# A change to a kernel

A Trainium2 kernel in raw Bass. Each change is traced through the code before it is run; then its result is given, and at the end why.

## The inputs

From the reference program:

~~~python
D_MODEL = 1024
BATCH = 1
SEQ = 256
DEPTH = 2
D_SSD = D_MODEL
SSD_HEADDIM = 64
SSD_HEADS = D_SSD // SSD_HEADDIM
SSD_GROUPS = 4
HEADS_PER_GROUP = SSD_HEADS // SSD_GROUPS
SSD_STATE = 128
CHUNK = 128
CONV_WIDTH = 3
CONV_XBC = D_SSD + 2 * SSD_GROUPS * SSD_STATE
D_SC = D_MODEL
SC_GROUPS = 16
D_MIX = D_SSD + D_SC
D_FF = ((8 * D_MODEL // 3 + 255) // 256) * 256
RMS_EPS = 1e-5
DT_MIN = 1e-3
DT_MAX = 1e-1
IN_COLS = D_SSD + CONV_XBC + 2 * SSD_HEADS + 3 * D_SC
SPLIT_POINTS = (D_SSD,
                D_SSD + CONV_XBC,
                D_SSD + CONV_XBC + SSD_HEADS,
                D_SSD + CONV_XBC + 2 * SSD_HEADS,
                D_SSD + CONV_XBC + 2 * SSD_HEADS + D_SC,
                D_SSD + CONV_XBC + 2 * SSD_HEADS + 2 * D_SC)
_first_inputs = first_inputs
_narrow_inputs = first_inputs
CONV_CH = D_MODEL // 2
CONV_WIDTH_2 = 31
DIFF_QK_DIM = 64
DIFF_V_DIM = 2 * DIFF_QK_DIM
DIFF_HEADS = D_MODEL // 256
MOBA_HEAD_DIM = 64
MOBA_TOPK = 3
def setup_inputs(seed=0):
    out = dict(first_inputs(seed))
    for name, value in second_inputs(seed + 1).items():
        if name != "x":
            out[name + "_2"] = value
    return out
def setup_inputs(seed=0):
    import zlib
    import numpy as np
    out = dict(_drawn_inputs(seed))
    spreads = {}
    factors = {'b_gate_2': 8.0,
     'conv_b_2': 8.0,
     'conv_ln_g_2': 199.419,
     'conv_ln_b_2': 200.0,
     'lam_q1_2': 6.345,
     'lam_k1_2': 8.0,
     'lam_q2_2': 7.489,
     'lam_k2_2': 200.0,
     'diff_subln_g_2': 200.0,
     'b_ff1_2': 7.892,
     'b_ff2_2': 2.874}
    for name, (base, spread) in spreads.items():
        noise = np.random.default_rng([zlib.crc32(name.encode()), seed]).standard_normal(out[name].shape)
        drawn = base * np.exp(spread * noise) if base else spread * noise
        out[name] = __import__('jax').numpy.asarray(drawn.astype(out[name].dtype))
    for name, factor in factors.items():
        out[name] = (out[name] * factor).astype(out[name].dtype)
    return out
~~~

## The kernel

This version passes the check below. Parts that the changes do not touch are left out, as marked.

~~~python
import math
from contextlib import ExitStack
import numpy as np
import concourse.bass as bass
from concourse import mybir
SEQ = 256
D = 1024
P = 128
DEPTH = 2
TOK = SEQ // P
EPS = 1e-5
HEADS = 16
# ... lines 13 to 15 left out
FF_TILES = D_FF // P
FF_PAIRS = FF_TILES // 2
# ... lines 18 to 38 left out
P2 = {}
# ... lines 40 to 42 left out
    P2[_name] = _at
# ... lines 44 to 53 left out
def constants():
# ... lines 55 to 57 left out
    low = i[:, None] >= i[None, :]
# ... lines 59 to 79 left out
class Chain:
    def __init__(self, engine, sem):
        self.engine, self.sem, self.n = engine, sem, 0
# ... lines 83 to 86 left out
    def sync(self, n=None):
        if self.n:
            self.engine.wait_ge(self.sem, self.n if n is None else n)
    def restart(self):
        self.sync()
        self.engine.sem_clear(self.sem)
        self.n = 0
# ... lines 94 to 132 left out
C1 = C1_FFN + 3 * FF_PAIRS
# ... lines 134 to 138 left out
U2_OUT = 28
U2_WO = U2_OUT + 12
U2_FF = U2_WO + 4
U2 = U2_FF + FF2_PAIRS
N_ROW_DMAS = 6
N_FFN_ROW_DMAS = 3 + 4
N_SECOND_ROW_DMAS = 11 + 1 + 1
P1_LATE = P1["ffn_w"]
TRANSPOSED = (0, 2, 1, 3, 4, 6, 5, 7)
RES_STEP, RES_COLS = 204, 208
CB2 = DEPTH * C1
UB2 = DEPTH * U1
DT_CHUNK = 1
PAIR_SLOTS = [12, 14, 16, 18, 20, 22, 24, 26]
GROUP_END = {PAIR_SLOTS[2 * g + 1]: g for g in range(GROUPS)}
ROW_SLOTS = [c - 2 for c in PAIR_SLOTS]
CONV_OPS = {4: 7, 5: 4, 6: 4, 7: 4, 8: 4, 9: 9, 10: 8, 11: 4, 12: 4, 13: 4, 14: 2, 15: 2, 16: 2, 17: 2, 18: 4, 19: 8, 20: 8,
            21: 10, 22: 8, 23: 8, 24: 4, 25: 5}
# ... lines 157 to 159 left out
def build(nc, a, consts, out):
    f32, f32r, bf16, i32 = mybir.dt.float32, mybir.dt.float32r, mybir.dt.bfloat16, mybir.dt.int32
    ALU, ACT, AX = mybir.AluOpType, mybir.ActivationFunctionType, mybir.AxisListType
    ds = bass.ds
    with ExitStack() as ctx:
# ... lines 165 to 172 left out
        nh, nl = inputs[:, :, 0, :], inputs[:, :, 1, :]
# ... lines 174 to 180 left out
        pall2 = sb("params_second", [P, DEPTH, NP2])
        pc1 = sb("params_first_layer", [P, NP1])
        pc2 = sb("params_second_layer", [P, NP2])
        in_cols = sb("input_norm_columns", [P, DEPTH, 2, 8])
        in_col = sb("input_norm_layer", [P, 2, 8])
# ... lines 186 to 190 left out
        tmp = [sb(f"pair{i}", [P, 2, SEQ]) for i in range(5)]
        small = sb("small", [P, 64])
# ... lines 193 to 199 left out
        with ExitStack() as c0:
            prow = sb("param_rows", [P, 16, P], c=c0)
            prow2 = sb("param_rows_second", [P, 4, P], c=c0)
# ... lines 203 to 234 left out
        acc = [ctx.enter_context(nc.psum_tensor(f"bank{i}", [P, 512], f32)) for i in range(4)]
        ring_banks = ctx.enter_context(nc.psum_tensor("ring_banks", [P, 4, 512], f32))
        ring = [ring_banks[:, i, :] for i in range(4)]
        def wide_bank(u, m):
            return ring[2 * (u % 2) + m]
# ... lines 240 to 246 left out
        rows2_loaded, lam_loaded, skip_loaded, skip_ready = sem("rows2_loaded"), sem("lam_loaded"), sem("skip_loaded"), sem("skip_ready")
        rows2_zero, lam_exp, rstd_ready, var_ready, root_ready, half_ready, n_first = sem("rows2_zero"), sem("lam_exp"), sem("rstd_ready"), sem("var_ready"), sem("root_ready"), sem("minus_half_ready"), sem("first_tokens_scaled")
# ... lines 249 to 251 left out
        act_chain, dve_chain = sem("act_chain"), sem("dve_chain")
        zero_ready, pt_ready, p_ready = sem("zero_ready"), sem("params_transposed"), sem("params_ready")
        h_added, ss_ready, first_squares = sem("h_added"), sem("squares_summed"), sem("first_squares")
        n_scaled, n_turned, n_fp, n_hi, n_ready = sem("n_scaled"), sem("n_turned"), sem("n_fp"), sem("n_hi"), sem("n_ready")
        out_mid, out_ready = sem("first_tokens_done"), sem("out_ready")
        in_col_ready = sem("in_col_ready")
# ... lines 258 to 270 left out
        fc_ready, prod_ready, hid_hi, hid_ready, acc_done = sem("fc_ready"), sem("prod_ready"), sem("hid_hi"), sem("hid_ready"), sem("acc_done")
        act_read, lam_done = sem("act_read"), sem("lam_done")
# ... lines 273 to 313 left out
        ident = K("ident")
# ... lines 315 to 432 left out
        def _(pe):
# ... lines 434 to 436 left out
            def low(c, cx, half):
                pe.wait_ge(w_ready, (cx + c) * 2 + (2 * RAW + 1 + half))
# ... lines 439 to 646 left out
            def keep_clock(n, b):
                for _ in range(n):
                    mm(b[:, :], zt[:, 0:P], zt[:, :], start=True, stop=True, skip_group_check=True)
            def turn_params():
# ... lines 651 to 653 left out
                last.then_inc(pt_ready, 1)
            def turned(r, with_params=False):
# ... lines 656 to 664 left out
                for b in range(4):
                    pe.wait_ge(n_scaled, r * 3 + min(b + 1, 3))
                    turn(1, 2 * b)
                    turn(1, 2 * b + 1).then_inc(n_turned, 1)
            pe.sem_inc(chunk_done, SPL)
            pe.wait_ge(zero_ready, 2)
            keep_clock(22, ring[3])
            pe.wait_ge(ident_loaded, 16)
            for l in range(DEPTH):
# ... lines 674 to 678 left out
                if l == 0:
# ... lines 680 to 682 left out
                    last.then_inc(pt_ready, 1)
# ... lines 684 to 777 left out
                for q in range(4):
# ... lines 779 to 781 left out
                    gemm_out(25 + q, cx, ring[2 * half:2 * half + 2], 8 + 4 * (q // 2), q < 2, False)
                    slot(25 + q)
                for q in range(4):
                    half = q % 2
                    pe.wait_ge(mixssd_ready, l * 4 + 2 + 2 * (q // 2))
                    gemm_out(29 + q, cx, ring[2 * half:2 * half + 2], 4 * (q // 2), False, q >= 2, out_mid if q >= 2 else None)
                    if q < 2:
                        slot(29 + q)
                keep_clock(8, acc[3])
# ... lines 791 to 794 left out
                for j in range((FF_PAIRS - 1) // 2):
                    for i in range(2):
                        c, x = C1_FFN + 2 + 3 * i, cx + j * 6
                        v, y = U1_FFN + 2 + 2 * i, ux + j * 4
                        gemm_wide(c, x, y + v + 3, v)
# ... lines 800 to 814 stand in the diff
                    if p:
                        pe.wait_ge(smax, l * 16 + 2 * p)
                    pe.wait_ge(qk_ready, l * 8 + (4 if p < 4 else 8))
                    f, i = p // 4, p % 4
                    for t, (lo, hi) in enumerate(spans):
# ... lines 820 to 825 left out
                def flip(n, b=2):
# ... lines 827 to 830 left out
                    for i in range(3):
                        last = nc.tensor.transpose(acc[b][:, i * P:(i + 1) * P], src[:, i * P:(i + 1) * P], ident)
# ... lines 833 to 948 left out
        def _(pool):
            pool.memset(prow[:, 0:6, :], 0.0).then_inc(zero_ready, 1)
            pool.memset(zt[:], 0.0).then_inc(zero_ready, 1)
            pool.memset(minus_half, -0.5).then_inc(half_ready, 1)
            pool.memset(in_cols[:], 0.0).then_inc(zero_ready, 1)
            def roots(r):
                for t in range(TOK):
                    pool.wait_ge(var_ready, r * 2 + t + 1)
                    nc.gpsimd.tensor_tensor(norm_small[:, 3, t:t + 1], norm_small[:, 2, t:t + 1], minus_half[:, 0:1], ALU.pow).then_inc(root_ready, 1)
            def spread_roots(k, n):
                pool.wait_ge(spread_var, k + 1)
                nc.gpsimd.tensor_tensor(small[:, 24:24 + n], small[:, 16:16 + n], minus_half[:, 0:n], ALU.pow).then_inc(spread_root, 1)
# ... lines 961 to 985 left out
            pool.wait_ge(zero_ready, 3)
# ... lines 987 to 992 left out
            for k in range(4 * DEPTH):
                if k and k % 4 == 0:
                    roots(k // 2 - 1)
                    roots(k // 2)
                if k == 4 * DEPTH - 1:
                    pool.wait_ge(y_done, HEADS // 2 * DEPTH)
                    pool.memset(prow2[:], 0.0).then_inc(rows2_zero, 1)
                if k % 4 == 0:
                    soft_plus(k // 4)
                spread_roots(k, TOK)
            pool.memset(hpad[:, :, 0:TAPS - 1], 0.0).then_inc(zero_ready, 1)
# ... lines 1004 to 1016 stand in the diff
            chain(nc.gpsimd.tensor_tensor(lam, e[:, :, 0], e[:, :, 1], ALU.subtract))
# ... lines 1018 to 1023 stand in the diff
                spread_roots(4 * DEPTH + 2 * l + 1, TOK)
                for m in range(4):
                    pool.wait_ge(ring_free, l * U2 + (UB2 + U2_OUT + 4 + m + RING + 1))
                    if m % 2 == 0:
                        pool.wait_ge(chunk_done, l * C2 + (CB2 + 31 + m // 2 + SPL + 1))
                    x = macc[:, 2 * m:2 * m + 2, :]
                    product = tmp[(0, 1, 3, 4)[m]]
                    nc.gpsimd.tensor_tensor(x, x, product[:], ALU.add).then_inc(pool_added, 1)
                for i in range(2):
                    roots(2 * DEPTH + 1 + 2 * l + i)
        @block.scalar
        def _(act):
            chain = Chain(act, act_chain)
            A = nc.scalar.activation
            def split_hi(c, cx, cr, n=1024, halves=(0, 1)):
                s, t = c % RAW, c % SPL
                if halves == (0,):
# ... lines 1041 to 1044 left out
                for i in halves:
                    A(whi[:, t, i * n:(i + 1) * n], raw[:, s, i * n:(i + 1) * n], ACT.Copy).then_inc(hi_done, 1)
            def multiplied(c, cx):
                act.wait_ge(chunk_done, cx + (c + SPL + 1))
            def square_sum(t, half):
                A(unit(n_tok, t, half), unit(h, t, half), ACT.Square, accum_out=norm_small[:, half, t:t + 1]).then_inc(ss_ready, 1)
            def scale_first(r):
                act.wait_ge(rstd_ready, r - 2 * DEPTH)
                for half in range(2):
                    o, x, y = unit(n_tok, 0, half), unit(h, 0, half), norm_small[:, 3, 0:1]
                    A(o, x, ACT.Identity, bias=norm_small[:, 5, 0:1], scale=y).then_inc(n_first, 1)
            act.wait_ge(zero_ready, 1)
# ... lines 1057 to 1059 left out
            for i, d in enumerate("fb"):
                for q, name in enumerate((f"dt_bias_{d}", f"a_log_{d}")):
                    fetch(nc.scalar, prow[88 + q:89 + q, 2:6:3, 16 * i:16 * i + 16], a[name].unsqueeze(0), ffn_rows_loaded)
            split_hi(0, 0, 0, halves=(0,))
            act.wait_ge(p_ready, 4)
            a_exp = pall1[0:32, :, P1["a_exp"]]
            def input_hi(r, weight):
                for i, k in enumerate(TRANSPOSED):
                    if r == 0 and i == 4:
                        split_hi(0, 0, 0, halves=(1,))
                    act.wait_ge(n_turned, r * 4 + (k // 2 + 1))
                    if i >= 2:
                        act.wait_ge(n_ready, r * 8 + (i - 1))
# ... lines 1073 to 1088 stand in the diff
                act.wait_ge(pc_ready, l * 2 + 1)
                input_hi(l * 2, "norm1")
                split_hi(1, cx, cr, columns(list1, 1))
                if l == 0:
                    act.wait_ge(pt_ready, 2)
                    for q in range(DEPTH):
                        for i in range(2):
                            off, n = P1_LATE + 88 * i, 88 + 2 * i
                            chain(A(pall1[:, q, off:off + n], acc[3][:, (2 * q + i) * P:(2 * q + i) * P + n], ACT.Copy))
                    chain.sync()
                    chain(A(a_exp, a_exp, ACT.Exp))
# ... lines 1100 to 1102 left out
                A(pc1[:, P1_LATE:NP1], pall1[:, ds(l, 1), P1_LATE:NP1].rearrange("p a n -> p (a n)"), ACT.Copy).then_inc(pc_ready, 1)
                def half(b, m):
                    return b[:, m * SEQ:(m + 1) * SEQ]
# ... lines 1106 to 1116 left out
                def heads_exp(p, i):
                    chain.sync()
                    A(decay[:, i, :], decay[:, i, :], ACT.Exp, scale=-1.0).then_inc(exp_ready, 1)
# ... lines 1120 to 1122 left out
                def group_hi(g):
                    act.wait_ge(y3_ready, l * 4 + g + 1)
                    A(hidh[:, 2 * g:2 * g + 2, :], yb, ACT.Copy).then_inc(y_hi, 1)
# ... lines 1126 to 1128 left out
                def extras(c):
                    if c == 5:
                        act.wait_ge(dtT, l + 1)
                        A(dtok[:].rearrange("p a b -> p (a b)"), acc[0][:, 0:128], ACT.Copy).then_inc(dtok_ready, 1)
                    if c == 6:
                        act.wait_ge(cs_done, l + 1)
                        A(sums, acc[2][0:32, :].rearrange("p (d t) -> p d t", d=2), ACT.Copy).then_inc(sums_ready, 1)
                        A(diag[:, 2, :], acc[3][:, 0:128], ACT.Copy).then_inc(cs_ready, 1)
# ... lines 1137 to 1145 left out
                for c in range(9):
                    multiplied(c, cx)
                    if c == DT_CHUNK:
                        act.wait_ge(dt_dve, l * 2 + 1)
                        A(dts[:, 1, :], dts[:, 1, :], ACT.Exp).then_inc(dt_act, 1)
# ... lines 1151 to 1165 left out
                for q in range(4):
# ... lines 1167 to 1173 left out
                    A(tmp[4][:], pair(ring[u % RING]), ACT.Tanh, scale=0.5).then_inc(th_ready, 1)
# ... lines 1175 to 1177 left out
                for j in range(4):
                    c, u = 13 + 3 * j, 12 + 3 * j
                    multiplied(c, cx)
                    A(tmp[0][:], pair(ring[u % RING]), ACT.Copy).then_inc(sc_mid, 1)
# ... lines 1182 to 1195 left out
                    A(hidh[:, 8 + 2 * j:10 + 2 * j, :], tmp[3][:], ACT.Copy).then_inc(mixsc_hi, 1)
# ... lines 1197 to 1211 left out
                def ffn_pair(c, x, xr, u, y, gs, gx, closes=False):
                    n = l * (2 * FF_PAIRS - 1) + (gx + gs) * 2
                    f = fcol[:, gs % 2, :]
                    A(f.rearrange("p (a h t) -> p a h t", a=4, h=2), ffn_cols[:, :, :, ds(gx * 2 + 2 * gs, 2)], ACT.Copy).then_inc(fc_ready, 1)
                    act.wait_ge(fc_ready, l * FF_PAIRS + gx + (gs + 1))
# ... lines 1217 to 1222 left out
                    def tanh():
                        act.wait_ge(taps_done, n + 1)
                        A(tmp[4][:], tmp[0][:], ACT.Tanh, scale=0.5).then_inc(th_ready, 1)
                    multiplied(c, x)
                    A(tmp[2][:], wide_low(u), ACT.Copy).then_inc(low_copied, 1)
                    split_hi(c + 2, x, xr)
                    middle(0, lambda m: tmp[2][:, m, :])
                    if closes:
                        tanh()
                        multiplied(c + 1, x)
                        for m in range(2):
                            k = 2 + m
                            last = A(tmp[1][:, m, :], half(wide_bank(u + 1, 0), m), ACT.Identity, bias=f[:, 12 + k:13 + k], scale=f[:, 4 + k:5 + k])
                        last.then_inc(conv_mid, 1)
                        split_hi(c + 3, x, xr)
                    else:
                        multiplied(c + 1, x)
                        A(tmp[3][:], wide_low(u + 1), ACT.Copy).then_inc(low_copied, 1)
# ... lines 1241 to 1245 left out
                    act.wait_ge(prod_ready, l * FF_PAIRS + gx + (gs + 1))
                    t0 = 2 * (gs % 2)
                    A(hidh[:, t0:t0 + 2, :], tmp[1][:], ACT.Copy).then_inc(hid_hi, 1)
                ffn_pair(C1_FFN, cx, cr, U1_FFN, ux, 0, 0)
                for j in range((FF_PAIRS - 1) // 2):
                    for i in range(2):
                        x, xr, y = cx + j * 6, cr + j * 2, ux + j * 4
                        c = C1_FFN + 2 + 3 * i
                        closes = i == 1 and j == (FF_PAIRS - 1) // 2 - 1
# ... lines 1255 to 1281 stand in the diff
                act.wait_ge(p_ready, 5)
                act.sem_inc(waited, 1)
                A(pc2[:], pall2[:, ds(l, 1), :].rearrange("p a n -> p (a n)"), ACT.Copy).then_inc(pc_ready, 1)
                act.wait_ge(pc_ready, l + (2 * DEPTH + 1))
                def exps(p):
                    for r in range(2):
                        act.wait_ge(smax, l * 16 + 2 * p + r + 1)
                        e = probs[r] if p < 4 else block_probs(2 * p - 4 + r)
                        for t, (lo, hi) in enumerate(spans):
                            k = 2 * r + t
                            last = A(e[:, lo:hi], e[:, lo:hi], ACT.Exp, bias=small[:, k:k + 1], scale=-1.0, accum_out=small[:, 8 + k:9 + k])
                        last.then_inc(e_done, 1)
                def scaled(m):
                    act.wait_ge(block_scales, l * 4 + m + 1)
                    for r in range(2):
                        e = block_probs(4 + 2 * m + r)
                        for t, (lo, hi) in enumerate(spans):
                            last = A(e[:, lo:hi], e[:, lo:hi], ACT.Copy, scale=small[:, 12 + 2 * r + t:13 + 2 * r + t])
                        last.then_inc(p_done, 1)
                def copy_pt(n, b=2):
# ... lines 1302 to 1304 left out
                    A(pt[:, n % 2, :], acc[b][:, 0:384], ACT.Copy).then_inc(pt_copied, 1)
# ... lines 1306 to 1310 left out
                def moba_hi(i):
                    act.wait_ge(pv_done, l * 12 + 6 + 2 * i)
                    A(hidh[:, 4 + i, :], acc[3][:, 0:SEQ], ACT.Copy).then_inc(m_hi, 1)
# ... lines 1314 to 1336 left out
                for c in range(28):
                    kind, b = list2[c][0], ring[c % RING]
                    multiplied(c, cx)
                    if kind == "conv_a":
                        if c:
                            act.wait_ge(h_conv, l * 2 + 1)
                        A(tmp[2][:], pair(b), ACT.Copy).then_inc(act_read, 1)
                    elif kind == "conv_g":
                        A(tmp[3][:], pair(b), ACT.Tanh, scale=0.5).then_inc(act_read, 1)
                    elif kind == "qk":
# ... lines 1347 to 1349 left out
                        A(tmp[i % 2][:], pair(b), ACT.Copy).then_inc(act_read, 1)
                    elif kind == "v":
                        col = 256 * (c - 8) if c < 10 else 512 + 256 * (c - 14)
                        A(vtok[:, :, col:col + 256], b[:, :].rearrange("p (t n) -> p t n", t=2), ACT.Copy).then_inc(act_read, 1)
                    else:
                        k = 2 * (c - 16)
                        A(gates[:, k:k + 2, :], wide_low(c), ACT.Copy).then_inc(gate_low, 1)
                    split_hi(c + 2, cx, cr)
                    if c == 25:
                        for q in range(2):
                            act.wait_ge(o_turned, l * 2 + q + 1)
                            A(hidh[:, 2 * q:2 * q + 2, :], pair(acc[q]), ACT.Copy, scale=p2("subln")).then_inc(o_hi, 1)
# ... lines 1362 to 1368 left out
                for t in range(TOK):
                    A(conv_normed[:, t, :], acc[t][:, :], ACT.Identity, bias=conv_shift[:, t:t + 1], scale=small[:, 24 + t:25 + t]).then_inc(conv_scaled, 1)
# ... lines 1371 to 1379 left out
                for q in range(2):
                    act.wait_ge(cact, l * 2 + q + 1)
                    A(hidh[:, 8 + 2 * q:10 + 2 * q, :], cacc[:, 2 * q:2 * q + 2, :], ACT.Copy).then_inc(chi, 1)
                split_hi(32, cx, cr, columns(list2, 32))
                split_hi(33, cx, cr, columns(list2, 33))
                for q in range(4):
# ... lines 1386 to 1390 left out
                    A(hidh[:, 2 * q:2 * q + 2, :], macc[:, 2 * q:2 * q + 2, :], ACT.Copy, scale=0.5).then_inc(mp_hi, 1)
# ... lines 1392 to 1396 left out
                def ff_pair(c, x, xr, u, y, gs, gx):
                    multiplied(c, x)
                    for m in range(2):
                        k = gx * 2 + (P2["b_ff1"] + 2 * gs + m)
                        last = A(tmp[gs % 3][:, m, :], wide_low(u + gx)[:, m, :], ACT.Identity, bias=pc2[:, ds(k, 1)], scale=1.0)
# ... lines 1402 to 1405 left out
                    A(hidh[:, t0:t0 + 2, :], tmp[3][:], ACT.Copy).then_inc(hid_hi, 1)
                ff_pair(C2_FF, cx, cr, U2_FF, ux, 0, 0)
                for j in range((FF2_PAIRS - 1) // 3):
                    for i in range(3):
                        x, xr, y = cx + j * 6, cr + j * 2, ux + j * 3
                        c = C2_FF + 1 + 2 * i
                        ff_pair(c, x, xr, U2_FF + 1 + i, y, 1 + i, j * 3)
# ... lines 1413 to 1418 stand in the diff
                act.wait_ge(last_mean, t + 1)
                for half in range(2):
                    A(gates[:, 8 + 4 * t + 2 * half:10 + 4 * t + 2 * half, :].rearrange("p a t -> p (a t)"), unit(h, t, half), ACT.Square, bias=mean_var[:, t, 0:1],
                      accum_out=norm_small[:, half, t:t + 1]).then_inc(ss_ready, 1)
        @block.vector
        def _(dve):
            V = nc.vector
            chain = Chain(dve, dve_chain)
            stt, ts, tt = V.scalar_tensor_tensor, V.tensor_scalar, V.tensor_tensor
            MUL, ADD, SUB = ALU.mult, ALU.add, ALU.subtract
            def split_lo(c, cx, halves=(0, 1), n=1024):
                s, t = c % RAW, c % SPL
                for i in halves:
                    dve.wait_ge(hi_done, cx * 2 + (2 * c + i + 1))
                    r = slice(i * n, (i + 1) * n)
                    tt(wlo[:, t, r], raw[:, s, r], whi[:, t, r].bitcast(f32), SUB).then_inc(w_ready, 1)
            def split_quarter(c, cx, i):
                s, t = c % RAW, c % SPL
                dve.wait_ge(hi_done, cx * 2 + (2 * c + i // 2 + 1))
                r = slice(i * 512, i * 512 + 512)
                ins = tt(wlo[:, t, r], raw[:, s, r], whi[:, t, r].bitcast(f32), SUB)
                if i % 2:
                    ins.then_inc(w_ready, 1)
                else:
                    chain(ins)
            def multiplied(c, cx):
                dve.wait_ge(chunk_done, cx + (c + SPL + 1))
            def half(b, m):
                return b[:, m * SEQ:(m + 1) * SEQ]
# ... lines 1448 to 1451 left out
            def ask_roots(sums, n, scale):
                ts(small[:, 16:16 + n], sums, scale, EPS, MUL, ADD).then_inc(spread_var, 1)
# ... lines 1454 to 1462 left out
            def root(r, t, centred):
                v, y = norm_small[:, 2, t:t + 1], norm_small[:, 3, t:t + 1]
                if centred:
                    chain.sync()
                    n = chain(V.bn_aggr(mean_var[:, t, :], stats[:, t, :, :]))
                    yield
                    chain.sync(n)
                    ts(v, mean_var[:, t, 1:2], EPS, None, ADD).then_inc(var_ready, 1)
                else:
                    n = chain(ts(v, norm_small[:, 0, t:t + 1], 1.0 / D, EPS, MUL, ADD))
                    yield
                    chain.sync(n)
                    stt(out=v, in0=norm_small[:, 1, t:t + 1], scalar=1.0 / D, in1=v, op0=MUL, op1=ADD).then_inc(var_ready, 1)
                yield
                if t == 0 and centred:
                    dve.wait_ge(root_ready, r * 2 + 1)
                    stt(out=norm_small[:, 5, 0:1], in0=mean_var[:, 0, 0:1], scalar=-1.0, in1=y, op0=MUL, op1=MUL).then_inc(rstd_ready, 1)
                    yield
            def steps(first, n):
                for _ in range(n):
                    next(first, None)
            def second_tokens(r, first, centred, half_summed=None, summed=None):
# ... lines 1485 to 1487 left out
                if not centred:
                    dve.wait_ge(ss_ready, half_summed)
                    next(second)
                    dve.wait_ge(root_ready, r * 2 + 1)
                    for half_ in range(2):
                        ts(unit(n_tok, 0, half_), unit(h, 0, half_), norm_small[:, 3, 0:1], None, MUL).then_inc(n_first, 1)
                    dve.wait_ge(ss_ready, summed)
# ... lines 1495 to 1497 left out
                for lo, hi in ((0, 256), (256, 512), (512, 1024)):
                    o, x, y = n_tok[:, 1, lo:hi], h[:, 1, lo:hi], norm_small[:, 3, 1:2]
                    if centred:
                        ins = ts(o, x, mean_var[:, 1, 0:1], y, SUB, MUL)
                    else:
                        ins = ts(o, x, y, None, MUL)
                    ins.then_inc(n_scaled, 1)
            def input_lo(r, weight):
                for i, k in enumerate(TRANSPOSED):
                    if r == 0 and i == 4:
                        split_lo(0, 0, halves=(1,))
                    dve.wait_ge(n_hi, r * 8 + (i + 1))
                    stt(out=nl[:, k, :], in0=half(acc[k // 2], k % 2), scalar=p1(weight, k), in1=nh[:, k, :].bitcast(f32),
                        op0=MUL, op1=SUB).then_inc(n_ready, 1)
# ... lines 1512 to 1537 stand in the diff
            dve.sem_inc(ring_free, RING)
            def first_square(t, half_, done):
                x = unit(h, t, half_)
                V.tensor_tensor_reduce(out=unit(n_tok, t, half_), in0=x, in1=x, scale=1.0, scalar=0.0, op0=MUL, op1=ADD,
                                       accum_out=norm_small[:, half_, t:t + 1]).then_inc(done, 1)
            for half_ in range(2):
                dve.wait_ge(x_loaded[half_], 16)
                first_square(0, half_, first_squares)
            first = root(0, 0, False)
            dve.wait_ge(first_squares, 2)
            steps(first, 2)
            for half_ in range(2):
                dve.wait_ge(x_loaded[2 + half_], 16)
                first_square(1, half_, ss_ready)
            second = root(0, 1, False)
            dve.wait_ge(ss_ready, 2)
            steps(second, 2)
            dve.wait_ge(root_ready, 1)
            for half_ in range(2):
                ts(unit(n_tok, 0, half_), unit(h, 0, half_), norm_small[:, 3, 0:1], None, MUL).then_inc(n_first, 1)
            dve.wait_ge(root_ready, 2)
            for lo, hi in ((0, 256), (256, 512), (512, 1024)):
                ts(n_tok[:, 1, lo:hi], h[:, 1, lo:hi], norm_small[:, 3, 1:2], None, MUL).then_inc(n_scaled, 1)
            dve.wait_ge(pt_ready, 1)
            for l in range(DEPTH):
                ts(pall1[:, l, 0:64], ring[0][:, l * P:l * P + 64], 0.5, None, MUL).then_inc(p_ready, 1)
                V.tensor_copy(pall1[:, l, 64:P1_LATE], ring[0][:, l * P + 64:l * P + P1_LATE]).then_inc(p_ready, 1)
            split_lo(0, 0, halves=(0,))
            chain.restart()
            for l in range(DEPTH):
# ... lines 1568 to 1595 left out
                def group_gate(g):
# ... lines 1597 to 1603 left out
                    stt(out=yb, in0=yb, scalar=0.5, in1=zz[:, 2 * g:2 * g + 2, :], op0=MUL, op1=MUL).then_inc(y2_ready, 1)
# ... lines 1605 to 1615 left out
                def group_lo(g):
                    dve.wait_ge(y_hi, l * 4 + g + 1)
                    tt(hidl[:, 2 * g:2 * g + 2, :], yb, hidh[:, 2 * g:2 * g + 2, :].bitcast(f32), SUB).then_inc(mixssd_ready, 1)
# ... lines 1619 to 1644 left out
                for c in range(9):
                    multiplied(c, cx)
                    if c == DT_CHUNK:
# ... lines 1648 to 1650 left out
                        stt(out=u_, in0=x, scalar=-1.0, in1=x, op0=MUL, op1=ALU.min).then_inc(dt_dve, 1)
                        dve.wait_ge(dt_act, l * 2 + 1)
                        ts(w, u_, 1.0, None, ADD).then_inc(dt_dve, 1)
# ... lines 1654 to 1667 left out
                    stt(out=y, in0=tmp[4][:], scalar=1.0, in1=y, op0=ADD, op1=MUL).then_inc(xbc_ready, 1)
                    extras(c)
                for q in range(4):
# ... lines 1671 to 1674 left out
                    stt(out=zz[:, 2 * q:2 * q + 2, :], in0=tmp[4][:], scalar=1.0, in1=pair(ring[u % RING]), op0=ADD, op1=MUL).then_inc(ring_free, 1)
# ... lines 1676 to 1678 left out
                for j in range(4):
# ... lines 1680 to 1686 left out
                    tt(tmp[1][:], tmp[0][:], pair(ring[(u + 1) % RING]), MUL).then_inc(ring_free, 1)
# ... lines 1688 to 1696 left out
                    tt(tmp[3][:], tmp[2][:], pair(ring[(u + 2) % RING]), MUL).then_inc(pb_ready, 1)
# ... lines 1698 to 1702 left out
                    tt(hidl[:, 8 + 2 * j:10 + 2 * j, :], tmp[3][:], hidh[:, 8 + 2 * j:10 + 2 * j, :].bitcast(f32), SUB).then_inc(mixsc_ready, 1)
                    extras(c + 2)
                for c in range(25, 33):
                    if c >= 31:
                        half_ = c - 31
                        for t in range(TOK):
# ... lines 1709 to 1713 left out
                            tt(x, x, ring[2 * half_ + t][:, :], ADD).then_inc(ring_free, 1)
                            if c == 32 and t == 0:
                                first = root(l * 2 + 1, 0, False)
                                dve.wait_ge(ss_ready, l * 8 + 5)
# ... lines 1718 to 1725 left out
                def ffn_pair(c, x, u, y, gs, gx, closes=False):
                    f = fcol[:, gs % 2, :]
                    n = l * (2 * FF_PAIRS - 1) + (gx + gs) * 2
                    def parts_added(side):
                        b = tmp[2 + side]
                        dve.wait_ge(low_copied, n + side + 1)
                        tt(b[:], wide_high(u + side), b[:], ADD).then_inc(ring_free, 1)
                    def taps(side, b, read=taps_done):
                        dve.wait_ge(ring_free, y + (u + side + RING + (1 if read is taps_done else 0)))
# ... lines 1735 to 1755 left out
                    stt(out=tmp[1][:], in0=tmp[0][:], scalar=0.5, in1=tmp[1][:], op0=MUL, op1=MUL).then_inc(prod_ready, 1)
                    if closes:
                        split_lo(c + 3, x, halves=(0,))
                    elif gx + gs:
                        split_lo(c + 4, x)
                    dve.wait_ge(hid_hi, l * FF_PAIRS + gx + (gs + 1))
                    t0 = 2 * (gs % 2)
                    tt(hidl[:, t0:t0 + 2, :], tmp[1][:], hidh[:, t0:t0 + 2, :].bitcast(f32), SUB).then_inc(hid_ready, 1)
                    if closes:
                        split_lo(c + 3, x, halves=(1,))
                ffn_pair(C1_FFN, cx, U1_FFN, ux, 0, 0)
                chain.restart()
                for j in range((FF_PAIRS - 1) // 2):
                    for i in range(2):
                        x, y = cx + j * 6, ux + j * 4
                        c = C1_FFN + 2 + 3 * i
                        closes = i == 1 and j == (FF_PAIRS - 1) // 2 - 1
                        ffn_pair(c, x, U1_FFN + 2 + 2 * i, y, 1 + i, j * 2, closes)
                        if closes:
                            split_lo(c + 4, x)
                    chain.restart()
                for q in range(4):
                    t, half_ = q // 2, q % 2
# ... lines 1779 to 1790 stand in the diff
            dve.wait_ge(zero_ready, 5)
            for l in range(DEPTH):
                cx, ux = l * C2 + CB2, l * U2 + UB2
                dve.wait_ge(in_col_ready, l + 1)
                shifted_lo(l * 2 + 2 * DEPTH, lambda k: in_col[:, 0, k:k + 1], lambda k: in_col[:, 1, k:k + 1], (0, cx) if l else None)
                split_lo(1, cx)
# ... lines 1797 to 1799 left out
                def residual(t, half_):
                    x, cols = unit(h, t, half_), slice(512 * half_, 512 * half_ + 512)
                    n = chain(stt(out=x, in0=unit(n_tok, t, half_), scalar=ALPHA, in1=scale_rows[:, 0, cols], op0=MUL, op1=MUL))
                    chain.sync(n)
                    chain(stt(out=x, in0=scale_rows[:, 1, cols], scalar=ALPHA, in1=x, op0=MUL, op1=ADD))
# ... lines 1805 to 1853 left out
                def block_recip(m):
                    dve.wait_ge(e_done, l * 16 + 10 + 2 * m)
                    V.reciprocal(small[:, 12:16], small[:, 8:12]).then_inc(block_scales, 1)
# ... lines 1857 to 1874 left out
                def extras(c):
# ... lines 1876 to 1878 left out
                    if 2 <= m < 5 and not late or m == 4 and late:
                        k = m - 2 + late
                        dve.wait_ge(m_hi, l * 4 + k + 1)
                        tt(hidl[:, 4 + k, :], acc[3][:, 0:SEQ], hidh[:, 4 + k, :].bitcast(f32), SUB).then_inc(moba_ready, 1)
# ... lines 1883 to 1890 left out
                for c in range(28):
                    kind, b = list2[c][0], ring[c % RING]
                    if kind == "gate":
                        k = 2 * (c - 16)
                        dve.wait_ge(gate_low, l * 12 + c - 15)
                        tt(gates[:, k:k + 2, :], wide_high(c), gates[:, k:k + 2, :], ADD).then_inc(ring_free, 1)
# ... lines 1897 to 1903 left out
                    if kind == "conv_g":
                        j = c // 2
                        stt(out=hpad[:, 2 * j:2 * j + 2, TAPS - 1:], in0=tmp[3][:], scalar=1.0, in1=tmp[2][:], op0=ADD, op1=MUL).then_inc(h_conv, 1)
# ... lines 1907 to 1911 left out
                    if c == 25:
                        for q in range(2):
                            dve.wait_ge(o_hi, l * 2 + q + 1)
                            stt(out=hidl[:, 2 * q:2 * q + 2, :], in0=pair(acc[q]), scalar=p2("subln"), in1=hidh[:, 2 * q:2 * q + 2, :].bitcast(f32),
                                op0=MUL, op1=SUB).then_inc(diff_ready, 1)
# ... lines 1917 to 1939 left out
                def gate_product(c, m):
                    first = c < 30
# ... lines 1942 to 1992 left out
                for c in range(36, 40):
                    if c >= 38:
                        half_ = c - 38
                        for t in range(TOK):
# ... lines 1997 to 2006 left out
                            if c == 39 and t == 0:
                                first = root(l * 2 + (2 * DEPTH + 1), 0, True)
# ... lines 2009 to 2054 left out
                for q in range(4):
# ... lines 2056 to 2066 left out
                    if q == 1:
                        first = root(l * 2 + (2 * DEPTH + 2), 0, True)
# ... lines 2069 to 2127 left out
~~~

## The check

Each version is built for the chip and then run in the instruction-level simulator with its race detector on. The run must end, and the outputs must be finite and agree with the reference within bounds. A version can fail by a data race, a semaphore race, a deadlock, NaN or inf, wrong values, a read of memory that it has not written, or a refusal by the build. The simulator fills memory that was never written with NaN and refuses most reads of bytes that still belong to an earlier tile. The race detector takes semaphore waits and drains, with what follows from them, as order. Queue order serves between TensorE's matmuls and transposes, except in the row-tile case below; on another engine it does not order a compute instruction's write after an earlier compute instruction's read, whatever the distance. It also counts as data races, when nothing orders them, two engines on one PSUM bank and 32-partition quadrant, reads included; two matmuls from different row tiles of one tiling mode into one bank and quadrant; and two Pool instructions in which different Q7 cores both read or both write the same 16 partitions, the cores being counted from each operand's start partition. A wait on an engine's compute instruction covers its earlier compute instructions. Most reads of SBUF or PSUM bytes last written under another tensor's name are refused, padding included.

## Change 1, to the kernel above

~~~diff
--- before.py
+++ after.py
@@ -800,15 +800,16 @@
                         if i == 1 and j == (FF_PAIRS - 1) // 2 - 1:
                             pe.wait_ge(ring_free, y + v + 4)
                             gemm(c + 1, x, None, y, [wide_bank(v + 1, 0)], 8, 256, nh, nl)
+                            if l == DEPTH - 1:
+                                pe.wait_ge(rows2_loaded, 16 * N_SECOND_ROW_DMAS)
+                                for q in range(2 * DEPTH):
+                                    last = nc.tensor.transpose(wide_bank(v + 1, 1)[:, q * P:(q + 1) * P], prow2[:, q, :], ident)
+                                last.then_inc(pt_ready, 1)
                         else:
                             gemm_wide(c + 1, x, y + v + 4, v + 1)
                         down(c + 2, x, 2 * i, i == 0 and j == 0, l * FF_PAIRS + j * 2 + (i + 1))
                 down_last(C1 - 1, cx, 0, l * FF_PAIRS + FF_PAIRS)
-                keep_clock(10, ring[3])
-            pe.wait_ge(rows2_loaded, 16 * N_SECOND_ROW_DMAS)
-            for i in range(2 * DEPTH):
-                last = nc.tensor.transpose(ring[2][:, i * P:(i + 1) * P], prow2[:, i, :], ident)
-            last.then_inc(pt_ready, 1)
+                keep_clock(10, ring[1])
             for l in range(DEPTH):
                 cx, ux = l * C2 + CB2, l * U2 + UB2
                 def scores(p):
@@ -1004,13 +1005,13 @@
             pool.memset(scale_rows[:, 1, :], 0.0).then_inc(zero_ready, 1)
             roots(2 * DEPTH - 1)
             pool.wait_ge(lam_loaded, 16 * 4)
+            pool.wait_ge(prod_ready, FF_PAIRS * (DEPTH - 1) + 1)
             chain(nc.gpsimd.tensor_tensor(lamv[:, 0:4:2], lamv[:, 0:4:2], lamv[:, 1:4:2], ALU.mult))
             chain.sync()
             for n in (32, 16, 8, 4, 2):
                 chain(nc.gpsimd.tensor_tensor(lamv[:, 0:4:2, :, 0:n], lamv[:, 0:4:2, :, 0:n], lamv[:, 0:4:2, :, n:2 * n], ALU.add))
                 chain.sync()
             nc.gpsimd.tensor_tensor(small[:, 8:8 + 2 * DEPTH].rearrange("p (l i) -> p i l", i=2), lamv[:, 0:4:2, :, 0], lamv[:, 0:4:2, :, 1], ALU.add).then_inc(lam_done, 1)
-            roots(2 * DEPTH)
             pool.wait_ge(lam_exp, 1)
             e = small[:, 0:2 * DEPTH].rearrange("p (l i) -> p l i", i=2)
             lam, subln = pall2[:, :, P2["lam"]], pall2[:, :, P2["subln"]]
@@ -1018,6 +1019,7 @@
             chain(nc.gpsimd.tensor_tensor(subln, subln, K("one_less_lambda", 2), ALU.mult))
             chain.sync()
             nc.gpsimd.tensor_tensor(lam, lam, K("lambda_init", 2), ALU.add).then_inc(p_ready, 1)
+            roots(2 * DEPTH)
             chain.restart()
             for l in range(DEPTH):
                 spread_roots(4 * DEPTH + 2 * l, 8)
@@ -1073,16 +1075,31 @@
                     A(nh[:, k, :], acc[k // 2][:, (k % 2) * SEQ:(k % 2 + 1) * SEQ], ACT.Copy, scale=p1(weight, k)).then_inc(n_hi, 1)
             def shifted_hi(r, gain, bias):
                 for i, k in enumerate(TRANSPOSED):
-                    y = tmp[i // 2 % 2][:, i % 2, :]
-                    if i % 2 == 0:
-                        act.wait_ge(n_fp, (r - 2 * DEPTH) * 4 + (i // 2 + 1))
-                    else:
-                        act.wait_ge(n_turned, r * 4 + (k // 2 + 1))
-                        if i >= 4:
-                            act.wait_ge(n_ready, r * 8 + (i - 3))
-                        chain(A(y, acc[k // 2][:, (k % 2) * SEQ:(k % 2 + 1) * SEQ], ACT.Identity, bias=bias(k), scale=gain(k)))
-                        chain.sync()
-                    A(nh[:, k, :], y, ACT.Copy).then_inc(n_hi, 1)
+                    act.wait_ge(n_turned, r * 4 + (k // 2 + 1))
+                    if i >= 2:
+                        act.wait_ge(n_ready, r * 8 + (i - 1))
+                    x = acc[k // 2][:, (k % 2) * SEQ:(k % 2 + 1) * SEQ]
+                    A(nh[:, k, :], x, ACT.Identity, bias=bias(k), scale=gain(k)).then_inc(n_hi, 1)
+                    if i % 2:
+                        act.wait_ge(n_hi, r * 8 + (i + 1))
+                        A(tmp[i // 2 % 2][:, 1, :], nh[:, k, :].bitcast(f32), ACT.Identity, bias=bias(k), scale=-1.0).then_inc(n_fp, 1)
+            def second_params():
+                act.wait_ge(pt_ready, 3)
+                act.wait_ge(zero_ready, 3)
+                for l in range(1, DEPTH):
+                    off = 2 * (l - 1) * P + P2["ln2_g"]
+                    chain(A(in_cols[:, l, :, :].rearrange("p a b -> p (a b)"), ring[3][:, off:off + 16], ACT.Copy))
+                chain(A(in_cols[:, 0, 0, :], ring[3][:, 109:117], ACT.Copy))
+                for l in range(DEPTH):
+                    off = 2 * l * P
+                    chain(A(pall2[:, l, 0:32], ring[3][:, off:off + 32], ACT.Copy, scale=0.5))
+                    chain(A(pall2[:, l, 32:109], ring[3][:, off + 32:off + 109], ACT.Copy))
+                    chain(A(pall2[:, l, 109:233], ring[3][:, off + P:off + P + 124], ACT.Copy, scale=0.5))
+                act.wait_ge(lam_done, 1)
+                chain.restart()
+                A(small[:, 0:2 * DEPTH], small[:, 8:8 + 2 * DEPTH], ACT.Exp).then_inc(lam_exp, 1)
+            def load_in_col(l):
+                A(in_col[:].rearrange("p a b -> p (a b)"), in_cols[:, ds(l, 1), :, :].rearrange("p l a b -> p (l a b)"), ACT.Copy).then_inc(in_col_ready, 1)
             for l in range(DEPTH):
                 cx, cr, ux = l * C1, l * (C1 // RAW), l * U1
                 A(pc1[:, 0:P1_LATE], pall1[:, ds(l, 1), 0:P1_LATE].rearrange("p a n -> p (a n)"), ACT.Copy).then_inc(pc_ready, 1)
@@ -1255,27 +1272,15 @@
                         ffn_pair(c, x, xr, U1_FFN + 2 + 2 * i, y, 1 + i, j * 2, closes)
                         if closes:
                             split_hi(c + 4, x, xr)
+                if l == DEPTH - 1:
+                    second_params()
+                    load_in_col(0)
                 for q in range(4):
                     act.wait_ge(h_added, l * 4 + q + 1)
                     square_sum(q // 2, q % 2)
                 chain.restart()
-            act.wait_ge(pt_ready, 3)
-            act.wait_ge(zero_ready, 3)
-            for l in range(1, DEPTH):
-                off = 2 * (l - 1) * P + P2["ln2_g"]
-                chain(A(in_cols[:, l, :, :].rearrange("p a b -> p (a b)"), ring[2][:, off:off + 16], ACT.Copy))
-            chain(A(in_cols[:, 0, 0, :], ring[2][:, 109:117], ACT.Copy))
-            for l in range(DEPTH):
-                off = 2 * l * P
-                chain(A(pall2[:, l, 0:32], ring[2][:, off:off + 32], ACT.Copy, scale=0.5))
-                chain(A(pall2[:, l, 32:109], ring[2][:, off + 32:off + 109], ACT.Copy))
-                chain(A(pall2[:, l, 109:233], ring[2][:, off + P:off + P + 124], ACT.Copy, scale=0.5))
-            act.wait_ge(lam_done, 1)
-            chain.restart()
-            A(small[:, 0:2 * DEPTH], small[:, 8:8 + 2 * DEPTH], ACT.Exp).then_inc(lam_exp, 1)
             for l in range(DEPTH):
                 cx, cr, ux = l * C2 + CB2, l * (C2 // RAW) + CB2 // RAW, l * U2 + UB2
-                A(in_col[:].rearrange("p a b -> p (a b)"), in_cols[:, ds(l, 1), :, :].rearrange("p l a b -> p (l a b)"), ACT.Copy).then_inc(in_col_ready, 1)
                 act.wait_ge(in_col_ready, l + 1)
                 shifted_hi(l * 2 + 2 * DEPTH, lambda k: in_col[:, 0, k:k + 1], lambda k: in_col[:, 1, k:k + 1])
                 split_hi(1, cx, cr)
@@ -1413,6 +1418,7 @@
                         if l < DEPTH - 1 or i < 2 or j < (FF2_PAIRS - 1) // 3 - 1:
                             split_hi(c + 3, x, xr)
                 if l < DEPTH - 1:
+                    load_in_col(l + 1)
                     scale_first(l * 2 + (2 * DEPTH + 2))
                 chain.restart()
             for t in range(TOK):
@@ -1512,26 +1518,21 @@
             def shifted_lo(r, gain, bias, rest=None):
                 def y(i):
                     return tmp[i // 2 % 2][:, i % 2, :]
-                def low(i):
-                    k = TRANSPOSED[i]
+                for i, k in enumerate(TRANSPOSED):
                     dve.wait_ge(n_hi, r * 8 + (i + 1))
-                    tt(nl[:, k, :], y(i), nh[:, k, :].bitcast(f32), SUB).then_inc(n_ready, 1)
-                for i in range(0, 8, 2):
-                    k = TRANSPOSED[i]
-                    if i >= 4:
-                        dve.wait_ge(n_ready, r * 8 + (i - 3))
-                    dve.wait_ge(n_turned, r * 4 + (k // 2 + 1))
-                    ts(y(i), half(acc[k // 2], k % 2), gain(k), bias(k), MUL, ADD).then_inc(n_fp, 1)
-                    if i:
-                        low(i - 2)
-                        low(i - 1)
-                    if i == 4 and rest is not None:
+                    if i % 2:
+                        dve.wait_ge(n_fp, (r - 2 * DEPTH) * 4 + (i // 2 + 1))
+                    else:
+                        if i >= 4:
+                            dve.wait_ge(n_ready, r * 8 + (i - 3))
+                        n = chain(ts(y(i), nh[:, k, :].bitcast(f32), -1.0, bias(k), MUL, ADD))
+                        chain.sync(n)
+                    stt(out=nl[:, k, :], in0=half(acc[k // 2], k % 2), scalar=gain(k), in1=y(i), op0=MUL, op1=ADD).then_inc(n_ready, 1)
+                    if i == 3 and rest is not None:
                         if r % 2:
                             split_quarter(*rest, 3)
                         else:
                             split_lo(*rest, halves=(1,))
-                low(6)
-                low(7)
             def bn(t, half_):
                 chain(V.bn_stats(stats[:, t, half_, :], unit(h, t, half_)))
             dve.sem_inc(w_ready, 2 * RAW)
@@ -1779,12 +1780,12 @@
                     if q < 3:
                         dve.wait_ge(acc_done, l * 3 + q + 1)
                     else:
-                        first = root(l * 2 + 2, 0, False)
-                        dve.wait_ge(ss_ready, l * 8 + 8)
-                        steps(first, 2)
                         multiplied(C1 - 1, cx)
                     x = unit(h, t, half_)
                     tt(x, x, acc[2 * half_ + t][:, :], ADD).then_inc(h_added, 1)
+                first = root(l * 2 + 2, 0, False)
+                dve.wait_ge(ss_ready, l * 8 + 8)
+                steps(first, 2)
                 dve.sem_inc(ring_free, U1 - U1_FFN - 2 * FF_PAIRS)
                 second_tokens(l * 2 + 2, first, False, l * 8 + 9, l * 8 + 10)
                 chain.restart()
~~~

### Trace

1. Hunks in order.
 - PE: the four `prow2` transposes move from after layer 1 into its closing FFN pair and target `wide_bank(v + 1, 1)`. `keep_clock(10, ...)` moves from `ring[3]` to `ring[1]`.
 - Pool: a wait on `prod_ready` is added before the `lamv` products, and `roots(2 * DEPTH)` moves behind the lambda work.
 - ACT: `shifted_hi` is rewritten (acc, nh, tmp[0..1], `n_fp`). `second_params` and `load_in_col` are new, and they read `ring[3]`.
 - ACT: `second_params` and `load_in_col(0)` are called before layer 1's final square sums, and `load_in_col(l + 1)` at a layer's end.
 - DVE: `shifted_lo` is rewritten, with `rest` run at i = 3.
 - DVE: `root(l * 2 + 2, ...)` moves behind the fourth residual add.

2. Bank of the transposes. `wide_bank(u, m)` is `ring[2 * (u % 2) + m]`. At i = 1, v = U1_FFN + 4 and v + 1 = U1_FFN + 5. For an even U1_FFN the closing gemm fills `ring[2]` and the transposes fill `ring[3]`, which is what ACT reads. The defining line of U1_FFN is left out. The earlier code kept the clock on `ring[3]` beside a closing gemm in `wide_bank(v + 1, 0)`, which fits an even value, and no printed line contradicts it.

3. Is `ring[3]` free at that time? Its last user is the odd unit two before. ACT reads it, then DVE: `parts_added` waits `low_copied` and increments `ring_free`. PE has passed `pe.wait_ge(ring_free, y + v + 4)`, the same threshold that `gemm_wide` takes before writing both banks of unit v + 1. The closing readers use `wide_bank(u + 1, 0)`, a different bank, so no PSUM collision arises. This closes on that wait.

4. Who overwrites `ring[3]` before ACT reads it? `keep_clock` now uses `ring[1]`. The next real writer is a second-phase unit, which needs `nh`, hence `n_hi` from `shifted_hi`, which stands after `second_params` on ACT. A wait on a compute instruction of ACT covers ACT's earlier compute instructions. Closed.

5. Is `ring[1]` free for `keep_clock`? Unit v (even) used banks 0 and 1. Its ACT copy and DVE add both precede the last `hid_ready`, for which `down_last(..., l * FF_PAIRS + FF_PAIRS)` is given the count. The DVE read precedes `hid_ready` in program order, and the ACT read is covered through `low_copied`. In layer 0 the next writer is PE itself. Closed.

6. Can PE hang on `rows2_loaded`? The row DMAs follow `rows2_zero`, which Pool raises at k = 7 after `y_done` reaches 16, in layer 1's SSD part. The fetch lines are left out. Nothing printed makes them depend on the end of layer 1's FFN. `prow2` bytes already had to survive until after the layer, so an earlier read meets the same content. `pt_ready` then goes 2 to 3, matching `act.wait_ge(pt_ready, 3)`.

7. Is there a cycle Pool/ACT/DVE? Pool: `roots(3)`, then `prod_ready >= FF_PAIRS + 1`, the first pair of layer 1. DVE reaches that pair with `root_ready` from `roots(3)` and nothing later. Pool then raises `lam_done`; ACT, past its FFN, takes `pt_ready` 3, `zero_ready` 3 and `lam_done` 1 and raises `lam_exp`; Pool finishes lambda (`p_ready` 5) and serves `roots(4)`. ACT's square sums come after and feed `var_ready`. No edge returns, so no deadlock.

8. `second_params` data. The in_cols and pall2 copies are chained, and `chain.restart()` waits for all of them. `load_in_col(0)` therefore reads finished columns, and the zero half of layer 0 comes from Pool's third `zero_ready`. Pool's reads of pall2 follow `lam_exp`, raised after that restart. The layer's closing `chain.restart()` has n = 0 and clears a semaphore with no increment pending. Closed.

9. Writing `in_col` for layer 1 at the end of layer 0. Its readers are ACT and DVE in the first shift of that layer. DVE's reads end in `n_ready`, and ACT's last read raises `n_fp`, which DVE waits for before its eighth `n_ready`. The gemms, `chunk_done` and many ACT waits follow. `in_col_ready` reaches 2 early, but the layer 0 wait for 1 has long passed. ACT increments it only, so no semaphore race.

10. `shifted_hi` by hand, TRANSPOSED = 0, 2, 1, 3, 4, 6, 5, 7, banks 0, 1, 0, 1, 2, 3, 2, 3. ACT item 0 reads bank 0 and raises `n_hi` 1. Item 1 reads bank 1 while DVE reads bank 0. Item 2 returns to bank 0 and waits `n_ready` 1, DVE's item 0. Item 3 waits 2, item 4 waits 3, item 7 waits 6 (DVE item 5, bank 3). DVE reads a bank only after the `n_hi` of that item, so two engines never share a bank. `n_turned` r*4 + k//2 + 1 covers PE's filling of it. Closed.

11. Does item 3 on ACT wait for something behind it? `n_ready` 2 needs DVE item 1, which needs `n_fp` 1, raised by ACT right after item 1. Four `n_fp` per r match (r - 2*DEPTH)*4 + i//2 + 1. The read of `nh` for tmp has its own wait on `n_hi` i + 1, so the same-engine read after write is fenced.

12. tmp slots. Odd items 1, 3, 5, 7 on ACT write tmp[0], tmp[1], tmp[0], tmp[1] at row 1. Item 5 overwrites what DVE item 1 read, and ACT has waited `n_ready` 4. Item 7 has waited 6 and needs 4. Even items on DVE use row 0: item 4 waits `n_ready` 1 and item 6 waits 3, each the reader four back. The value goes through `chain.sync(n)` before the `stt`. First writes still come after `n_turned`, directly or through `n_hi`, as with the removed lines.

13. Arithmetic and operands. nl = gain * x + (bias - nh), which equals y - nh up to fp32 rounding. The `stt` has one PSUM tensor (acc) and one SBUF tensor, within the Trainium skill's PSUM limit of one PSUM tensor input. ACT's form scale * x + bias is what its page gives. `nh.bitcast(f32)` as an input is fine.

14. `rest` at i = 3: `split_lo` or `split_quarter(..., 3)` waits `hi_done` of chunk halves. `shifted_hi` contains no split, and the earlier code waited for it in the middle too. ACT's split line before the call is left out, but its order against `shifted_hi` is unchanged. No new cycle is visible.

15. DVE's residual adds. ACT's mid-norm sums bring `ss_ready` to l*8 + 6, and the four final sums give 7, 8, 9, 10. Token 0 is complete at 8, the value waited for. Moving the root behind the q = 3 add touches other columns of h and another accumulator. `steps(first, 2)` leaves `var_ready` raised before `second_tokens(…, 9, 10)`, which needs root r*2 + 1. `root` syncs its chain before the restart.

16. `small`: Pool writes 8:12, ACT reads them after `lam_done` and writes 0:4, Pool reads those after `lam_exp`. Pool's `roots(4)` now follows that read, so DVE's later overwrite of `small` is ordered more strongly than before. Phase 1 roots use columns 16 and up. Closed.

17. Weighing. No fault follows from the printed lines. The riskiest new access is ACT reading every acc bank in `shifted_hi` beside DVE; `act.wait_ge(n_ready, r * 8 + (i - 1))` closes it. Residual risks are the parity of U1_FFN and the unseen issue point of the second row DMAs. The forecast is a pass.

Verdict before the run: it passes the check (chance of passing: 82 in 100).

### Result

The version passed the check. It also gave the right result on a Trainium2 chip.

## Why change 1 passed

A near version failed with a data race:

~~~text
PsumBankConflict: PSUM bank conflict (core 0): Activation READ(bank0) and the earlier DVE READ(bank0) both use PSUM bank 0, partitions 0-31, and nothing orders them: the earlier instruction is DVE instruction #944 and engine Activation is only synchronized with DVE instructions through #941.
[cut]
~~~

From that version to this one (the hunks that bear on the fault; one other is left out):

~~~diff
--- before.py
+++ after.py
@@ -1078,10 +1077,11 @@
                 for i, k in enumerate(TRANSPOSED):
                     act.wait_ge(n_turned, r * 4 + (k // 2 + 1))
+                    if i >= 2:
+                        act.wait_ge(n_ready, r * 8 + (i - 1))
                     x = acc[k // 2][:, (k % 2) * SEQ:(k % 2 + 1) * SEQ]
                     A(nh[:, k, :], x, ACT.Identity, bias=bias(k), scale=gain(k)).then_inc(n_hi, 1)
-                    if i in BY_ACT:
-                        if i > 4:
-                            act.wait_ge(n_ready, r * 8 + (i - 3))
-                        A(tmp[i // 2 % 2][:, i % 2, :], x, ACT.Identity, bias=bias(k), scale=gain(k)).then_inc(n_fp, 1)
+                    if i % 2:
+                        act.wait_ge(n_hi, r * 8 + (i + 1))
+                        A(tmp[i // 2 % 2][:, 1, :], nh[:, k, :].bitcast(f32), ACT.Identity, bias=bias(k), scale=-1.0).then_inc(n_fp, 1)
             def second_params():
                 act.wait_ge(pt_ready, 3)
@@ -1519,35 +1519,19 @@
                 def y(i):
                     return tmp[i // 2 % 2][:, i % 2, :]
-                made = {}
-                def full(i):
-                    k = TRANSPOSED[i]
-                    if i >= 4:
-                        dve.wait_ge(n_ready, r * 8 + (i - 3))
-                    dve.wait_ge(n_turned, r * 4 + (k // 2 + 1))
-                    made[i] = chain(ts(y(i), half(acc[k // 2], k % 2), gain(k), bias(k), MUL, ADD))
-                def low(i):
-                    k = TRANSPOSED[i]
-                    if i in BY_ACT:
-                        dve.wait_ge(n_fp, (r - 2 * DEPTH) * len(BY_ACT) + (BY_ACT.index(i) + 1))
+                for i, k in enumerate(TRANSPOSED):
+                    dve.wait_ge(n_hi, r * 8 + (i + 1))
+                    if i % 2:
+                        dve.wait_ge(n_fp, (r - 2 * DEPTH) * 4 + (i // 2 + 1))
                     else:
-                        chain.sync(made[i])
-                    dve.wait_ge(n_hi, r * 8 + (i + 1))
-                    tt(nl[:, k, :], y(i), nh[:, k, :].bitcast(f32), SUB).then_inc(n_ready, 1)
-                full(0)
-                full(1)
-                low(0)
-                full(2)
-                low(1)
-                if rest is not None:
-                    if r % 2:
-                        split_quarter(*rest, 3)
-                    else:
-                        split_lo(*rest, halves=(1,))
-                full(4)
-                low(2)
-                low(3)
-                full(6)
-                for i in range(4, 8):
-                    low(i)
+                        if i >= 4:
+                            dve.wait_ge(n_ready, r * 8 + (i - 3))
+                        n = chain(ts(y(i), nh[:, k, :].bitcast(f32), -1.0, bias(k), MUL, ADD))
+                        chain.sync(n)
+                    stt(out=nl[:, k, :], in0=half(acc[k // 2], k % 2), scalar=gain(k), in1=y(i), op0=MUL, op1=ADD).then_inc(n_ready, 1)
+                    if i == 3 and rest is not None:
+                        if r % 2:
+                            split_quarter(*rest, 3)
+                        else:
+                            split_lo(*rest, halves=(1,))
             def bn(t, half_):
                 chain(V.bn_stats(stats[:, t, half_, :], unit(h, t, half_)))
~~~

The easiest place to break was ACT and DVE both reading the `acc` banks in the second phase's input shift. Each bank serves two items: 0 and 2 share bank 0, 1 and 3 bank 1, 4 and 6 bank 2, 5 and 7 bank 3.

Two waits make them alternate. DVE takes `dve.wait_ge(n_hi, r * 8 + (i + 1))` before its `stt` reads `acc`. ACT takes `act.wait_ge(n_ready, r * 8 + (i - 1))` from item 2 on, so DVE's item i - 2 has ended. ACT's second output reads `nh`, not PSUM.

The near version had neither fence on the bank. Its DVE `full(i)` waited for `n_turned`, and from item 4 also for DVE's own `n_ready` of item i - 4, before `ts(y(i), half(acc[k // 2], k % 2), ...)`; ACT waited only for `n_turned` before its `n_hi` instruction. The message, DVE #944 reading bank 0 with ACT synchronized only through #941, is likely `full(0)` or `full(2)` against ACT's item 0 or 2; it does not name the lines.

The rule is in the check and in the Trainium skill's PSUM page: two engines on one bank and quadrant conflict, reads included. The page calls it a hardware error on trn2; the near version on a chip is not run.

The trace in hindsight. The forecast was right. Step 10 decided it: recounted, ACT items 2, 3, 6 and 7 wait for `n_ready` 1, 2, 5 and 6 above `r * 8`, which cover DVE items 0, 1, 4 and 5, the previous users of the same banks. Steps 11 and 12 recount correctly too: four `n_fp` per shift, and `tmp` readers four items back.

Step 1 has one false detail: it says that `second_params` and `load_in_col` both read `ring[3]`. Only `second_params` does; `load_in_col` reads `in_cols`. Nothing later rests on it, and step 8 has it right.

Step 2 rested on the unprinted `U1_FFN`, step 5 on the body of `down_last`, step 6 on the unprinted row fetches, step 14 on a left-out split line. The pass with correct chip output supports the even value and shows that the row loads finish.

To carry over. When two engines read the same PSUM bank in turn, check a wait in each direction for every item: the second reader on the first, and the first reader's return to that bank on the second. A shared wait on the producer orders neither reader against the other.
